# A change to a kernel

A Trainium2 kernel in raw Bass. Each change is traced through the code before it is run; then its result is given, and at the end why.

## The inputs

From the reference program:

~~~python
D_MODEL = 1024
BATCH = 1
SEQ = 256
DEPTH = 2
CHUNK = 64
N_MIXERS = 2
N_A_LAYERS = (DEPTH + 1) // 2
N_B_LAYERS = DEPTH // 2
N_VRES = max(N_B_LAYERS - 1, 0)
PLE_DIM = 256
D_FF = 2816
RMS_EPS = 1e-6
GMLP_BLOCK = 128
GMLP_WIDTH = 2 * D_MODEL
GMLP_GROUPS = 8
GMLP_GROUP_DIM = GMLP_WIDTH // GMLP_GROUPS
LN_EPS = 1e-5
RWKV_HEAD_DIM = 64
RWKV_HEADS = D_MODEL // RWKV_HEAD_DIM
DECAY_LORA = 64
AAA_LORA = 64
MV_LORA = 32
GATE_LORA = 160
GN_EPS = 64e-5
N_MIXERS_2 = 3
D_HEAD = 64
ROT_DIM = D_HEAD // 4
ROPE_THETA = 500000.0
NEG_INF = -1e30
N_NORMS = 8
A_PAIRS = ((128, 1), (512, 4), (2048, 16))
A_HEADS = 8
A_BLOCK = 64
B_HEADS = 16
B_KV_HEADS = 4
B_RADIUS = 128
B_BLOCK = 128
C_HEADS = 16
GRID_W = 64
NA_ROWS = 8
NA_COLS = 16
NA_QC = 16
NA_KC = 2 * NA_QC
_drawn_inputs = setup_inputs
def setup_inputs(seed=0):
    out = dict(first_inputs(seed))
    for name, value in second_inputs(seed + 1).items():
        if name != "x":
            out[name + "_2"] = value
    return out
def setup_inputs(seed=0):
    import zlib
    import numpy as np
    out = dict(_drawn_inputs(seed))
    spreads = {}
    factors = {'b_a0': 2.72, 'b_k_k': 8.0, 'b_sink_2': 8.0}
    for name, (base, spread) in spreads.items():
        noise = np.random.default_rng([zlib.crc32(name.encode()), seed]).standard_normal(out[name].shape)
        drawn = base * np.exp(spread * noise) if base else spread * noise
        out[name] = __import__('jax').numpy.asarray(drawn.astype(out[name].dtype))
    for name, factor in factors.items():
        out[name] = (out[name] * factor).astype(out[name].dtype)
    return out
~~~

## The kernel

This version passes the check below. Parts that the changes do not touch are left out, as marked.

~~~python
from contextlib import ExitStack
import numpy as np
import concourse.bass as bass
from concourse import mybir
F32 = mybir.dt.float32
F32R = mybir.dt.float32r
BF16 = mybir.dt.bfloat16
ALU = mybir.AluOpType
ACT = mybir.ActivationFunctionType
AX = mybir.AxisListType.X
P = 128
T = 2
S = T * P
# ... lines 14 to 28 left out
N_RAW = 3
N_W = 7
STAGES = (("ffn", 0, 0, 0), ("gmlp", 0, 0, 0), ("ffn", 0, 0, 1), ("ple", 0, 0, 0),
# ... lines 32 to 80 left out
    def up(self, *key, by=1):
        assert key not in self.now, (self.name, key)
        self.value += by
        self.now[key] = self.value
        return self.sem, by
    def restart(self):
        self.said, self.now, self.value = self.now, {}, 0
class On:
    def __init__(self, e, final):
        self.e, self.final, self.passed = e, final, {}
    def wait_ge(self, count, *key):
        if self.final:
            value = count.said[key]
            if self.passed.get(count.name, 0) < value:
                self.passed[count.name] = value
                self.e.wait_ge(count.sem, value)
    def wait_all(self, these):
        for count, *key in these:
            self.wait_ge(count, *key)
class Nothing:
    def then_inc(self, *a):
        return self
# ... lines 103 to 106 left out
    def activation(self, *a, **k):
        return self
    def tensor_tensor(self, *a, **k):
        return self
    def tensor_scalar(self, *a, **k):
        return self
    def scalar_tensor_tensor(self, *a, **k):
        return self
# ... lines 115 to 131 left out
        self.at, self.size, self.last = at, (k1 - k0) * n, last
class Layer:
    def __init__(self, nk, blocks, chunks, first, kc=4, pc=2, head=1, tail=1):
# ... lines 135 to 147 left out
        self.first = first
# ... lines 149 to 155 left out
def layers_of(A):
    layers, chunks = {}, []
    def add(n, name, nk, blocks, **k):
        first = sum(len(l.parts) for l in layers.values())
# ... lines 160 to 164 left out
    for n, (kind, block, layer, i) in enumerate(STAGES):
        if kind == "ffn":
            w13, w2 = (("ffn_w13", "ffn_w2"), ("ffn_wi_2", "ffn_wo_2"))[block]
# ... lines 168 to 181 left out
        elif kind == "dilated":
# ... lines 183 to 190 left out
        else:
            wg, wp = (("ple_w_gate", "ple_w_proj"), ("ple_gate_2", "ple_proj_2"))[block]
# ... lines 193 to 195 left out
class Net:
    def __init__(self, nc, A, out, ctx, stages):
# ... lines 198 to 200 left out
        self.last_part = sum(len(l.parts) for (n, _), l in self.layers.items() if n < stages)
        self.all_chunks = sum(1 for c in self.chunks if c[3] < self.last_part)
        def at(name, offset, shape, dt):
            return nc.alloc_sbuf_tensor_at(name, shape, dt, offset=BASE + offset)
# ... lines 205 to 210 left out
        self.GT = at("GT", o, [P, 2, P], F32)
# ... lines 212 to 222 left out
        self.XH = at("XH", o, [P, DK, S], F32R)
        self.XL = at("XL", o + 8192, [P, DK, S], F32R)
# ... lines 225 to 233 left out
        EO = o
# ... lines 235 to 241 left out
        PO = o
        self.PT = at("PT", o, [P, T, PD], F32)
        self.PH = at("PH", o + 2048, [P, PD // P, S], F32R)
        self.PL = at("PL", o + 4096, [P, PD // P, S], F32R)
        o += 6144
# ... lines 247 to 253 stand in the diff
        self.gYL = at("gYL", EO + 16384, [P, 16, S], F32R)
        self.gWR = [self.gW, at("gWR", EO + 28672, [P, 8, P], F32)]
        wide = [P, T, D]
        self.R = at("rR", EO, wide, F32)
        self.K = at("rK", EO + 8192, wide, F32)
# ... lines 259 to 281 left out
        first, second = (RO + ((c0 + i) % N_RAW) * 8192 for i in (1, 2))
# ... lines 283 to 318 left out
        def count(name):
            self.counts.append(Count(ctx.enter_context(nc.semaphore(name)), name))
            return self.counts[-1]
        self.d_raw = [count(f"d_raw{i}") for i in range(N_RAW)]
        self.d_first = count("d_first")
        self.d_bc = [count(f"d_bc{i}") for i in range(3)]
        self.d_h = [count(f"d_h{t}") for t in range(T)]
        self.d_g, self.d_ident, self.d_late, self.d_p = (count(f"d_{x}") for x in ("g", "ident", "late", "p"))
        self.d_out = count("d_out")
        self.d_one = {}
        for x in ("ws", "masks", "cum", "g1", "a1", "w1", "g2", "g2b0", "g2b1", "a2", "w2", "lnx0", "lnx1", "rk0", "rk1",
                  "dil", "dilrope", "gqa", "gqarope", "sink"):
# ... lines 331 to 338 stand in the diff
        self.sc, self.tanh, self.gate, self.gated = (count(x) for x in ("sc", "tanh", "gate", "gated"))
        self.hid_hi, self.hid_lo = count("hid_hi"), count("hid_lo")
        self.weighed, self.msum, self.rstd, self.resid = (count(x) for x in ("weighed", "msum", "rstd", "resid"))
        self.p_hi, self.p_lo, self.embedded, self.gated_e = (count(x) for x in ("p_hi", "p_lo", "embedded", "gated_e"))
        self.product = count("product")
        self.moved = count("moved")
        self.made = count("made")
        self.figured = count("figured")
        self.columns, self.used_columns, self.place = {}, 0, {}
        self.restart()
    def restart(self):
# ... lines 350 to 352 left out
        self.bank_busy = [[] for _ in range(8)]
        self.bc_busy = [[] for _ in range(3)]
        self.last_square = None
    def bank(self, i):
        return self.banks[i // 2][:, (i % 2) * 512:(i % 2) * 512 + 512]
# ... lines 358 to 364 left out
    def gains(self, n):
        kind, block, layer, i = STAGES[n]
        return block, (layer * 8 + NORM_IN[kind][i]) * DK
    def gain_out(self, n):
        kind, block, layer, i = STAGES[n]
        return self.A[("norm_g", "norm_g_2")[block]][layer, NORM_OUT[kind][i]]
    def follows(self, n):
        return n + 1 < len(STAGES) and STAGES[n + 1][0] != "rwkv"
    def pe_keep(self, pe, bank, count):
        for i in range(count):
# ... lines 375 to 382 left out
    def turn_bank(self, pe, key, *until):
        i = 6 + self.n_turns % 2
        self.n_turns += 1
        self.place["turn", key] = i
        return self.take_bank(pe, i, *until)
    def linear(self, pe, n, name, xh, xl, ready, until, during):
        layer = self.layers[n, name]
        step, pairs = 0, {}
        for t, p in layer.order:
# ... lines 392 to 397 left out
            hi = self.wh[p.j % N_W][:, 0:p.size].rearrange("p (k n) -> p k n", n=p.n)
            lo = self.wl[p.j % N_W][:, 0:p.size].rearrange("p (k n) -> p k n", n=p.n)
            pe.wait_ge(self.rounded, p.j)
            pe.wait_ge(self.left, p.j)
            for k in range(p.k0, p.k1):
                step += 1
                during(step)
                pe.wait_all(ready(k, t))
                a, b = xh[:, k, t * P:(t + 1) * P], xl[:, k, t * P:(t + 1) * P]
                h, l = hi[:, k - p.k0, :], lo[:, k - p.k0, :]
                pe.e.matmul(o, a, h, start=(k == 0), stop=False)
                pe.e.matmul(o, a, l, start=False, stop=False)
# ... lines 410 to 416 stand in the diff
            pe.wait_ge(self.resid, n - 1, t, b)
        for i in range(4):
            k = 4 * b + i
# ... lines 420 to 426 stand in the diff
        for i in range(2):
            for t in range(T):
                pe.wait_ge(self.gated, n, b, t)
                m = pe.e.transpose(bank[:, i * S + t * P:i * S + (t + 1) * P],
                                   hid[:, t * FB + i * P:t * FB + (i + 1) * P], self.ident[:, :])
        m.then_inc(*self.turned.up("hid", n, b))
    def pe_turn_next(self, pe, n, name, step):
        layer = self.layers[n, name]
        if self.follows(n) and n + 1 < self.n_stages and layer.tail == 4:
            if step == layer.steps - 2:
                self.pe_turn_x(pe, n + 1, 0, 0)
# ... lines 438 to 444 stand in the diff
            self.pe_turn_x(pe, n, 1, 1)
    def pe_start(self, pe):
        bank = self.turn_bank(pe, "gains", (self.consts, "gains"))
        pe.wait_ge(self.d_ident)
        pe.wait_ge(self.d_g)
        pe.e.transpose(bank[:, 0:P], self.TMP[:, 0, 0, 0:P], self.ident[:, :]).then_inc(*self.turned.up("gains"))
        for b in range(2):
            self.pe_turn_x(pe, 0, 0, b)
    def pe_late(self, pe):
        gs = self.TMP[:, 0, 0, :]
        bank = self.turn_bank(pe, "late", (self.consts, "late"))
# ... lines 456 to 459 left out
    def pe_turn_p(self, pe, n):
        bank = self.turn_bank(pe, ("p", n + 1), (self.p_hi, n + 1), (self.p_lo, n + 1))
# ... lines 462 to 467 left out
    def pe_ffn(self, pe, n):
        second = STAGES[n][3] == 1
        def up(step):
            if n == 0 and step == 4:
                pe.wait_all(self.bank_busy[1])
                self.pe_keep(pe, self.bank(1), 6)
            self.pe_turn_own(pe, n, step)
            if n == 0 and step == 30:
                self.pe_late(pe)
            if second and step == 40:
                self.pe_turn_p(pe, n)
            if step == 32:
                self.pe_turn_hidden(pe, n, 0)
            elif step >= 44 and (step - 44) % 16 == 0:
                self.pe_turn_hidden(pe, n, (step - 44) // 16 + 1)
# ... lines 483 to 486 left out
        self.linear(pe, n, "up", self.XH, self.XL, self.x_ready(n), lambda b, t: [(self.gated, n, b, t)], up)
        self.linear(pe, n, "out", self.AH, self.AL, lambda k, t: [(self.hid_hi, n, k // 2), (self.hid_lo, n, k // 2)],
                    lambda b, t: [(self.weighed, n, 1, t)], down)
    def pe_ple(self, pe, n):
        self.linear(pe, n, "embed", self.PH, self.PL, lambda k, t: [(self.p_hi, n), (self.p_lo, n)],
                    lambda b, t: [(self.embedded, n, b, t)], lambda step: self.pe_turn_own(pe, n, step))
        self.linear(pe, n, "out", self.XH, self.XL, self.x_ready(n), lambda b, t: [(self.tanh, n, b, t)],
# ... lines 494 to 499 left out
    def round(self, act, j):
# ... lines 501 to 505 left out
            act.wait_ge(self.used[1], j - N_W)
        act.e.activation(self.wh[j % N_W][:, 0:p.size], self.raw[p.chunk % N_RAW][:, p.at:p.at + p.size],
                         ACT.Copy).then_inc(*self.rounded.up(j))
    def square(self, act, x, total, *key):
        if self.last_square is not None:
# ... lines 511 to 520 stand in the diff
            if n == 0:
                act.wait_ge(self.d_h[t])
            else:
                act.wait_ge(self.resid, n - 1, t, b)
            self.square(act, self.H[:, t, b * 512:(b + 1) * 512], ss[:, b:b + 1], "x", n, t, b)
    def act_own(self, act, n, i):
# ... lines 527 to 531 left out
        own = STAGES[n][0] == "dilated"
# ... lines 533 to 540 left out
    def act_out(self, act, n):
# ... lines 542 to 544 left out
        for i, p in enumerate(layer.parts):
            tail = i - (len(layer.parts) - layer.tail)
            if STAGES[n][0] == "ffn" and i == 2:
# ... lines 548 to 568 left out
    def before_rwkv(self, n):
        return n + 1 < self.n_stages and STAGES[n + 1][0] == "rwkv"
    def goes_on(self, n):
        return self.follows(n) and n + 1 < self.n_stages
    def act_start(self, act):
        act.e.dma_start(self.ident[:, :], self.A["c_ident"]).then_inc(*self.d_ident.up(by=16))
        act.wait_ge(self.turned, "gains")
        act.e.activation(self.GT[:, 0, :], self.bank(self.place["turn", "gains"])[:, 0:P], ACT.Copy).then_inc(
            *self.consts.up("gains"))
# ... lines 578 to 584 left out
    def act_late(self, act):
        bank = self.bank(self.place["turn", "late"])
        act.wait_ge(self.turned, "late")
        act.e.activation(self.GT[:, 1, :], bank[:, 0:P], ACT.Copy).then_inc(*self.consts.up("gains2"))
        act.e.activation(self.MT[:, 0:56], bank[:, P:P + 56], ACT.Copy).then_inc(*self.consts.up("late"))
    def act_hidden(self, act, n, b):
        bank = self.bank(self.place["turn", ("hid", n, b)])
        act.wait_ge(self.turned, "hid", n, b)
        act.e.activation(self.AH[:, 2 * b:2 * b + 2, :], bank.rearrange("p (k s) -> p k s", k=2), ACT.Copy).then_inc(
            *self.hid_hi.up(n, b))
    def act_p(self, act, n):
        bank = self.bank(self.place["turn", ("p", n + 1)])
        act.wait_ge(self.turned, "p", n + 1)
        act.e.activation(self.PH[:, :, :], bank.rearrange("p (k s) -> p k s", k=2), ACT.Copy).then_inc(
            *self.p_hi.up(n + 1))
    def act_ffn(self, act, n):
        layer = self.layers[n, "up"]
        sc = self.cols(2 * T, "sc", n)
        for i, p in enumerate(layer.parts):
# ... lines 604 to 606 left out
            if STAGES[n][3] == 1 and i == 9:
# ... lines 608 to 613 left out
            if i % 4 == 3:
                b = i // 4
                for t in range(T):
# ... lines 617 to 620 left out
                    act.e.activation(self.att[b % 3][:, t * FB:(t + 1) * FB], self.pair((n, "up", b))[t][:, 0:FB],
                                     ACT.Tanh, scale=sc[:, t:t + 1]).then_inc(*self.tanh.up(n, b, t))
        self.act_out(act, n)
    def act_ple(self, act, n):
        layer = self.layers[n, "embed"]
        for i, p in enumerate(layer.parts):
# ... lines 627 to 630 left out
            for t in range(T):
                act.wait_ge(self.used[t], layer.end[i])
                act.wait_ge(self.resid, n - 1, t, 1)
                act.e.activation(self.TMP[:, t, i, 0:512], self.pair((n, "embed", i))[t], ACT.Copy).then_inc(
# ... lines 635 to 652 left out
    def act_gate(self, act, n, b, t):
# ... lines 654 to 660 left out
        act.e.activation(th[:, :], self.pair((n, "out", b))[t], ACT.Tanh, scale=hr[:, t:t + 1]).then_inc(
# ... lines 662 to 664 left out
    def leave(self, dve, j):
        if j >= self.last_part:
            return
        p = self.parts[j]
        dve.wait_ge(self.rounded, j)
# ... lines 670 to 698 stand in the diff
        if n and i == 0:
            self.dve_x(dve, n, 1)
            if self.goes_on(n - 1):
                self.leave(dve, self.layers[n - 1, "out"].parts[-1].j + N_W)
    def dve_weigh(self, dve, n, b, t, y):
        g = self.place["bc", ("gain", n)]
        dve.wait_ge(self.d_bc[g], "gain", n)
        if STAGES[n][0] != "ple":
# ... lines 707 to 729 left out
    def weight(self, n):
        kind = STAGES[n][0]
        return (0.5 if kind == "ple" else 1.0), (0.5 if kind == "ffn" else 1.0)
    def dve_out(self, dve, n):
        layer = self.layers[n, "out"]
        half = len(layer.parts) // 2
        first = len(layer.parts) - layer.tail
        for i, p in enumerate(layer.parts):
            if STAGES[n][0] == "ffn" and i == 2:
# ... lines 739 to 752 left out
                for p in layer.parts[first:first + 2]:
                    self.leave(dve, p.j + N_W)
        if self.before_rwkv(n):
            return
        for p in layer.parts[max(first, half):-1] if self.goes_on(n) else layer.parts[max(first, half):]:
# ... lines 758 to 765 stand in the diff
        self.leave(dve, 1)
        self.dve_x(dve, 0, 1)
        for j in range(2, N_W):
            self.leave(dve, j)
    def dve_hidden(self, dve, n, b):
        bank = self.bank(self.place["turn", ("hid", n, b)])
        hi, lo = (x[:, 2 * b:2 * b + 2, :] for x in (self.AH, self.AL))
        dve.wait_ge(self.hid_hi, n, b)
        dve.e.tensor_tensor(lo, bank.rearrange("p (k s) -> p k s", k=2), hi.bitcast(F32), ALU.subtract).then_inc(
            *self.hid_lo.up(n, b))
    def dve_p(self, dve, n):
        bank = self.bank(self.place["turn", ("p", n + 1)])
        dve.wait_ge(self.p_hi, n + 1)
        dve.e.tensor_tensor(self.PL[:, :, :], bank.rearrange("p (k s) -> p k s", k=2), self.PH[:, :, :].bitcast(F32),
                            ALU.subtract).then_inc(*self.p_lo.up(n + 1))
    def dve_ffn(self, dve, n):
        layer = self.layers[n, "up"]
        sc = self.cols(2 * T, "sc", n)
        for i, p in enumerate(layer.parts):
            self.dve_own(dve, n, i)
            if STAGES[n][3] == 1 and i == 9:
# ... lines 787 to 837 left out
    def rsqrt(self, pool, x, scale, eps, *key):
        pool.e.tensor_scalar(x, x, scale, eps, ALU.mult, ALU.add).then_inc(*self.rs.up("eps", *key))
# ... lines 840 to 849 left out
    def pool_gain(self, pool, n):
        i = self.spread(pool, self.gain_out(n), "gain", n)
        self.bc_busy[i] = [(self.weighed, n, 1, 1)]
    def pool_out(self, pool, n):
# ... lines 854 to 860 left out
        split = STAGES[n][0] == "dilated"
# ... lines 862 to 883 left out
    def pool_ffn(self, pool, n):
        _, block, layer, i = STAGES[n]
        rs, sc = self.cols(T, "rs", n), self.cols(2 * T, "sc", n)
        if i == 1:
            if n > 3:
                pool.wait_ge(self.turned, "p", self.before_p(n))
            pool.e.dma_start(self.PT[:, :, :], self.A[("p", "p_2")[block]][layer, 0].rearrange(
# ... lines 891 to 898 left out
    def before_p(self, n):
        return max(m + 1 for m in range(n) if STAGES[m][0] == "ffn" and STAGES[m][3] == 1)
# ... lines 901 to 907 left out
    def load(self, sp, c):
        src, k, n, _ = self.chunks[c]
        to = self.raw[c % N_RAW][:, 0:k * n].rearrange("p (k n) -> p k n", k=k)
# ... lines 911 to 914 left out
        if c == 0:
            to = to.rearrange("p k (s n) -> p k s n", s=2)
            for i, (k0, s) in enumerate(((0, 0), (0, 1), (2, 0), (2, 1))):
                signal = self.d_first.up(s, by=16) if k0 == 0 else self.d_raw[0].up(*(("half", 0), (0,))[s], by=16)
                sp.e.dma_start(to[:, k0:k0 + 2, s, :], src[:, k0:k0 + 2, s, :]).then_inc(*signal)
            return
        if len(src.shape) == 4:
            to = to.rearrange("p k (s n) -> p k s n", s=2)
            sp.e.dma_start(to[:, :, 0, :], src[:, :, 0, :]).then_inc(*self.d_raw[c % N_RAW].up("half", c, by=16))
            to, src = to[:, :, 1, :], src[:, :, 1, :]
        sp.e.dma_start(to, src).then_inc(*self.d_raw[c % N_RAW].up(c, by=16))
# ... lines 926 to 954 left out
    def pe_gmlp(self, pe, n):
        def during(step):
            self.pe_turn_own(pe, n, step)
            if step == 24:
                for q in range(2):
                    bank = self.turn_bank(pe, ("ws", q), (self.moved, "ws", q))
# ... lines 961 to 966 left out
            for c in range(3):
                if step == 16 * (5 + c) + (5, 2, 2)[c]:
                    self.pe_gmlp_mix(pe, c)
                turn = 16 * (5 + c) + (12, 10, 10)[c]
                if step in (turn, turn + 1):
# ... lines 972 to 993 left out
        bank = self.turn_bank(pe, ("y", q), (self.moved, "y", q), (self.made, "yl", q))
# ... lines 995 to 1001 left out
    def act_gmlp(self, act, n):
# ... lines 1003 to 1005 left out
        for i, p in enumerate(layer.parts):
            self.act_own(act, n, i)
            if i == 5:
                for q in range(2):
                    act.wait_ge(self.turned, "ws", q)
                    act.e.activation(self.gW[:, 4 * q:4 * q + 4, :], self.bank(self.place["turn", ("ws", q)]).rearrange(
                        "p (g i) -> p g i", g=4), ACT.Copy).then_inc(*self.moved.up("ws", q))
# ... lines 1013 to 1043 left out
    def act_gmlp_turned(self, act, c):
        for q in (2 * c, 2 * c + 1):
            act.wait_ge(self.turned, "y", q)
            act.e.activation(self.gYH[:, 2 * q:2 * q + 2, :], self.bank(self.place["turn", ("y", q)]).rearrange(
                "p (k s) -> p k s", k=2), ACT.Copy).then_inc(*self.moved.up("y", q))
# ... lines 1049 to 1079 left out
    def dve_gmlp_gated(self, dve, g2):
        bs, pair = self.MT[:, 48:56], self.pair(("mix", g2))
        dve.wait_ge(self.consts, "late")
# ... lines 1083 to 1090 left out
    def dve_gmlp_turned(self, dve, c):
        for q in (2 * c, 2 * c + 1):
            dve.wait_ge(self.moved, "y", q)
            dve.e.tensor_tensor(self.gYL[:, 2 * q:2 * q + 2, :], self.bank(self.place["turn", ("y", q)]).rearrange(
                "p (k s) -> p k s", k=2), self.gYH[:, 2 * q:2 * q + 2, :].bitcast(F32), ALU.subtract).then_inc(
# ... lines 1096 to 1142 left out
    def dve_rope(self, dve, x, heads, RP, TR, loads, key, free):
        for t in range(T):
# ... lines 1145 to 1150 left out
            for i, (y, z) in enumerate(((a, cs), (b, sn), (b, cs), (a, sn))):
                dve.e.tensor_tensor(tr[i], y, z, ALU.mult).then_inc(*self.made.up("turn", key, t, i))
            dve.wait_ge(self.made, "turn", key, t, 3)
            dve.e.tensor_tensor(a, tr[0], tr[1], ALU.subtract).then_inc(*self.made.up("turned0", key, t))
            dve.e.tensor_tensor(b, tr[2], tr[3], ALU.add).then_inc(*self.made.up("turned", key, t))
            free = [(self.made, "turned", key, t)]
    DIL_FIRST = 27
    def pe_dilated(self, pe, n):
        first = self.n_pairs
        def turn(b):
# ... lines 1161 to 1195 left out
        bank = self.turn_bank(pe, "rsp", (self.moved, "rsp"))
# ... lines 1197 to 1256 left out
    def act_dilated(self, act, n):
        layer = self.layers[n, "in"]
        rs = self.cols(T, "rsp", n)
        def take(b):
            for t in range(T):
                to = self.dVD[:, t, b - 6, :] if b >= 6 else self.TMP[:, t, b % 2, 0:512]
# ... lines 1263 to 1268 left out
                act.e.activation(to, self.pair((n, "in", b))[t], ACT.Copy, scale=rs[:, t:t + 1]).then_inc(
                    *self.moved.up("qkv", b, t))
        first, last = self.DIL_FIRST, len(layer.parts)
        for i, p in enumerate(layer.parts[:first]):
            self.act_own(act, n, i)
            if i == 1:
                act.e.activation(self.dCP[:, :].rearrange("p (c b) -> p c b", c=4), self.ident[:, :].rearrange(
                    "p (b c) -> p c b", c=4), ACT.Copy).then_inc(*self.moved.up("dcp"))
            if i == 3:
                act.wait_ge(self.product, "rsp")
                act.e.activation(rs, self.bank(self.place["turn", "rsp"])[:, 0:T], ACT.Copy).then_inc(
# ... lines 1280 to 1283 left out
        for k in range(first, last + 1):
# ... lines 1285 to 1293 left out
            if 1 <= i <= 8:
                for u in range(2):
                    act.wait_ge(self.turned, "dpt", i - 1)
                    act.e.activation(self.dPT[i - 1][:, u, :], self.bank(self.place["turn", ("dpt", i - 1, u)]),
                                     ACT.Copy).then_inc(*self.moved.up("dpt", i - 1, u))
        for t in range(T):
            act.wait_ge(self.product, "o", t)
            for e in range(2):
                act.e.activation(self.dil_out(self.XH, t, e), self.dil_sum(t, e), ACT.Copy).then_inc(
# ... lines 1303 to 1331 left out
    def dve_dilated(self, dve, n):
        layer = self.layers[n, "in"]
        loads = [(self.d_one["dilrope"],)]
        first, last = self.DIL_FIRST, len(layer.parts)
# ... lines 1336 to 1356 left out
        for t in range(T):
            for e in range(2):
                dve.wait_ge(self.moved, "o", t, e)
                dve.e.tensor_tensor(self.dil_out(self.XL, t, e), self.dil_sum(t, e), self.dil_out(self.XH, t, e).bitcast(F32),
                                    ALU.subtract).then_inc(*self.made.up("o", t, e))
# ... lines 1362 to 1399 left out
    def dve_dil_qk(self, dve, b):
        to = self.dQT if b < 3 else self.dKT
# ... lines 1402 to 1404 left out
            dve.e.tensor_copy(to[:, c:c + 2, :], self.bank(self.place["turn", ("qk", b, p)]).rearrange(
                "p (i s) -> p i s", i=2)).then_inc(*self.made.up("qk", b, p))
# ... lines 1407 to 1413 left out
    def pe_gqa(self, pe, n):
        first = self.n_pairs % 3
        def turn(b):
# ... lines 1417 to 1489 left out
        bank = self.take_bank(pe, k, (self.moved, "go", i), (self.made, "go", i))
# ... lines 1491 to 1497 left out
    def act_gqa(self, act, n):
        layer = self.layers[n, "in"]
        rs = self.cols(T, "rs", n)
        def take(b):
            to = self.qKT if b == 0 else self.qQT
            for p in (0, 2):
                act.wait_ge(self.turned, "gqk", b, p)
                c = p if b == 0 else 4 * (b - 1) + p
                act.e.activation(to[:, c:c + 2, :], self.bank(self.place["turn", ("gqk", b, p)]).rearrange(
                    "p (i s) -> p i s", i=2), ACT.Copy).then_inc(*self.moved.up("qk", b, p))
        for i, p in enumerate(layer.parts):
# ... lines 1509 to 1524 left out
            if i % 4 == 3:
                b = i // 4
                c = (2, 0, 1)[b]
                for t in range(T):
                    act.wait_ge(self.used[t], layer.end[b])
                    act.wait_ge(self.rs, n, T - 1)
                    act.e.activation(self.qQS[:, t, c * 512:(c + 1) * 512], self.pair((n, "in", b))[t], ACT.Copy,
                                     scale=rs[:, t:t + 1]).then_inc(*self.moved.up("gqkv", b, t))
# ... lines 1533 to 1546 left out
    def act_gqa_turned(self, act, i):
# ... lines 1548 to 1550 left out
        act.e.activation(self.qPT[i % 2][:, 1, :, :], self.bank(self.place["turn", ("gpt", i, 1)]).rearrange(
            "p (j n) -> p j n", n=P), ACT.Copy).then_inc(*self.moved.up("gpt", i))
    def act_gqa_out(self, act, i):
        kv, t = i // 2, i % 2
        act.wait_ge(self.product, "go", i)
        act.e.activation(self.XH[:, 2 * kv:2 * kv + 2, t * P:(t + 1) * P], self.bank(
            self.place["go", i])[:, 0:S].rearrange("p (a s) -> p a s", a=2), ACT.Copy).then_inc(*self.moved.up("go", i))
# ... lines 1558 to 1606 left out
        dve.e.tensor_copy(self.qPT[i % 2][:, 0, :, :], self.bank(self.place["turn", ("gpt", i, 0)]).rearrange(
            "p (j n) -> p j n", n=P)).then_inc(*self.made.up("gpt", i))
    def dve_gqa_out(self, dve, i):
        kv, t = i // 2, i % 2
        hi, lo = (x[:, 2 * kv:2 * kv + 2, t * P:(t + 1) * P] for x in (self.XH, self.XL))
        dve.wait_ge(self.moved, "go", i)
        dve.e.tensor_tensor(lo, self.bank(self.place["go", i])[:, 0:S].rearrange("p (a s) -> p a s", a=2),
                            hi.bitcast(F32), ALU.subtract).then_inc(*self.made.up("go", i))
    def dve_gqa_top(self, dve, n, i):
# ... lines 1616 to 1632 left out
        dve.e.tensor_tensor(es.rearrange("p (b a) -> p b a", b=2), sk, mx.rearrange("p (b a) -> p b a", b=2),
                            ALU.subtract).then_inc(*self.made.up("sink", i))
# ... lines 1635 to 1663 left out
        bank = self.turn_bank(pe, ("h", t, q), (self.made, "ht", t, q))
# ... lines 1665 to 1732 left out
    def act_normed(self, act, t):
        act.wait_ge(self.rs, "h", t)
        act.e.activation(self.hn[:, t, :], self.H[:, t, :], ACT.Copy, scale=self.cols(T, "hss")[:, t:t + 1]).then_inc(
            *self.moved.up("hn", t))
    def act_mixed(self, act, m, t, q):
        act.wait_ge(self.made, "mixed", m, t, q)
        act.e.activation(self.rwkv_input(m)[0][:, 4 * q:4 * q + 4, t * P:(t + 1) * P], self.mixed(m, t, q).rearrange(
            "p (k s) -> p k s", k=4), ACT.Copy).then_inc(*self.moved.up("xm", m, t, q))
    def act_rwkv_in(self, act, n):
# ... lines 1742 to 1748 left out
        for name, to in (("k", self.K), ("r", self.R), ("v", self.VV)):
            layer = self.layers[n, name]
            for i, p in enumerate(layer.parts):
# ... lines 1752 to 1758 left out
                if i % 4 == 3:
                    for t in range(T):
                        act.wait_ge(self.used[t], layer.end[p.b])
                        act.e.activation(to[:, t, p.b * 512:(p.b + 1) * 512], self.pair((n, name, p.b))[t], ACT.Copy).then_inc(
                            *self.moved.up(name, p.b, t))
    def act_beside_k(self, act, i):
# ... lines 1765 to 1771 left out
        if i == 7:
# ... lines 1773 to 1776 left out
            act.e.activation(th[0:32, 1, 0:S], self.bank(7)[0:32, 0:S], ACT.Tanh, scale=0.5).then_inc(
# ... lines 1778 to 1780 left out
            act.e.activation(th[0:32, 1, 0:S], th[0:32, 1, 0:S], ACT.Copy, scale=0.5, bias=0.5).then_inc(
# ... lines 1782 to 1798 left out
    def act_rates(self, act, b, t):
        for which, to in (("a", self.AA), ("w", self.LW)):
            x = to[:, t, b * 512:(b + 1) * 512]
            act.wait_ge(self.made, "sig", which, b, t)
            act.e.activation(x, x, ACT.Tanh, scale=0.5).then_inc(*self.moved.up("sig", which, b, t))
        for which, to, f in (("a", self.AA, 0.5), ("w", self.LW, -0.5 * EXP_HALF)):
            x = to[:, t, b * 512:(b + 1) * 512]
            act.wait_ge(self.moved, "sig", which, b, t)
            act.e.activation(x, x, ACT.Copy, scale=f, bias=f).then_inc(
                *self.moved.up("aa" if which == "a" else "lw", *(() if (b, t) == (1, 1) else (b, t))))
    def act_beside_v(self, act, i):
        if i == 0:
            self.act_rates(act, 1, 1)
        if 1 <= i < 5:
            b, t = divmod(i - 1, 2)
            act.wait_ge(self.product, "lora2", "g", b, t)
            act.e.activation(self.GG[:, t, b * 512:(b + 1) * 512], self.bank(6 + t), ACT.Copy).then_inc(
# ... lines 1816 to 1818 left out
    def act_decay(self, act, t, b, to):
# ... lines 1820 to 1826 left out
        act.e.activation(to[0], banks[0], ACT.Exp).then_inc(*self.moved.up("e1", t, b))
        act.e.activation(to[1], banks[0], ACT.Exp, scale=-1.0).then_inc(*self.moved.up("e2", t, b))
        act.wait_ge(self.product, "decay", t, b, 1)
        act.e.activation(to[2], banks[1], ACT.Exp).then_inc(*self.moved.up("decay", t, b))
# ... lines 1831 to 1835 left out
    def dve_turned_h(self, dve, n, t, q):
        HT, DX = self.HT, self.DX
        block, c = self.gains(n)
        g = self.GT[:, block, c + 4 * q:c + 4 * q + 4].unsqueeze(2).broadcast_to([P, 4, P])
        k, at = slice(4 * q, 4 * q + 4), t * P
        dve.wait_ge(self.turned, "h", t, q)
        dve.e.tensor_tensor(HT[:, k, at:at + P], self.bank(self.place["turn", ("h", t, q)]).rearrange("p (k s) -> p k s", k=4),
                            g, ALU.mult).then_inc(*self.made.up("ht", t, q))
# ... lines 1844 to 1847 left out
        first = max(at, 1)
        dve.e.tensor_tensor(DX[:, k, first:at + P], HT[:, k, first - 1:at + P - 1], HT[:, k, first:at + P],
                            ALU.subtract).then_inc(*self.made.up("dx", t, q))
    def dve_mix(self, dve, m, t, q):
        i = 4 * (1, 0, 2).index(m) + 2 * t + q if m < 2 else 0
        to, at = self.mixed(m, t, q).rearrange("p (k s) -> p k s", k=4), slice(t * P, (t + 1) * P)
        dve.wait_ge(self.made, "dx", t, q)
        dve.wait_ge(self.consts, "late")
# ... lines 1856 to 1868 left out
    def dve_mix_low(self, dve, m, t, q):
        hi, lo = (x[:, 4 * q:4 * q + 4, t * P:(t + 1) * P] for x in self.rwkv_input(m))
        dve.wait_ge(self.moved, "xm", m, t, q)
        dve.e.tensor_tensor(lo, self.mixed(m, t, q).rearrange("p (k s) -> p k s", k=4), hi.bitcast(F32),
                            ALU.subtract).then_inc(*self.made.up("xm", m, t, q))
# ... lines 1874 to 1880 left out
        first = self.layers[n, "k"].parts[0].j
# ... lines 1882 to 1899 left out
    def dve_mix_small(self, dve, which, k0, k1):
        m, to = {"g": (5, 0), "w": (3, 1), "a": (4, 0)}[which]
# ... lines 1902 to 1934 left out
        for part, (which, to) in enumerate((("a", self.AA), ("w", self.LW))):
# ... lines 1936 to 1984 left out
    def dve_unit(self, dve, t):
# ... lines 1986 to 1988 left out
        dve.e.tensor_tensor(self.per_head(KK[:, t, :]), self.per_head(KK[:, t, :]),
                            inv.unsqueeze(2).broadcast_to([P, NH, HD]), ALU.mult).then_inc(*self.made.up("unitk", t))
# ... lines 1991 to 1993 left out
        c, at = slice(h * 512, (h + 1) * 512), 64 + 16 * t + 8 * h
# ... lines 1995 to 2000 left out
    def dve_decay(self, dve, t, b, es):
        c = slice(b * 512, (b + 1) * 512)
        R, K, AA, KK = (x[:, t, c] for x in (self.R, self.K, self.AA, self.KK))
# ... lines 2004 to 2067 left out
    def scan_steps(self):
# ... lines 2069 to 2083 left out
        side = {1: [("state", 1), ("bonus", 0, 0), ("bonus", 0, 1)], 2: [("yo", 0)], 3: [("centre", 0, 0)],
                4: [("square", 0, 0), ("centre", 0, 1)], 5: [("var", 0, 0), ("square", 0, 1), ("gain", 0, 0)]}
# ... lines 2086 to 2088 left out
        steps += [("fin", 1, 0), ("var", 0, 1), ("gain", 0, 1), ("fin", 1, 1), ("scale", 0, 0), ("add", 0, 0),
                  ("scale", 0, 1), ("add", 0, 1), ("seen", 2), ("turn", 0, 0), ("turn", 0, 1), ("state", 2)]
        return steps
    SCAN_TAIL = (("seen", 3), ("part", 6), ("yo", 1), ("centre", 1, 0), ("square", 1, 0), ("centre", 1, 1), ("var", 1, 0),
                 ("square", 1, 1), ("gain", 1, 0), ("var", 1, 1), ("gain", 1, 1), ("scale", 1, 0), ("add", 1, 0),
                 ("scale", 1, 1), ("turn", 1, 0), ("add", 1, 1), ("turn", 1, 1))
    SCAN_BESIDE = {2: (("seen", 3), ("yo", 1)), 13: (("turn", 1, 0),), 17: (("turn", 1, 1),)}
# ... lines 2096 to 2107 left out
    def pe_rwkv_scan(self, pe, n):
# ... lines 2109 to 2116 left out
        self.linear(pe, n, "out", self.XH, self.XL, lambda k, t: [(self.moved, "ro", t, k // 4), (self.made, "ro", t, k // 4)],
                    lambda b, t: [(self.weighed, n, 1, t)], during)
    def pe_scan(self, pe, kind, *a):
# ... lines 2120 to 2137 left out
        elif kind == "turn":
# ... lines 2139 to 2145 left out
    def pe_scan_decays(self, pe, i):
        bank, _ = self.scan_pair(pe, ("scl", i), (self.moved, "scl", i))
# ... lines 2148 to 2162 left out
    def pe_scan_gram(self, pe, t, o):
# ... lines 2164 to 2173 left out
        for i, name in enumerate(("lm", "kr")):
            banks = self.scan_pair(pe, (name, t, o), (self.made, name, t, o))
            for r in range(4):
                for e, x in self.UNITS:
                    h, toks = self.HALF[x], slice(e * HD, e * HD + HD)
                    m = pe.e.matmul(banks[x][self.HALF[e], r * P:(r + 1) * P].rearrange("p (i n) -> p i n", i=2),
                                    B[h, r, i, toks], A[h, 4 * o + r, 0:2, toks], start=True, stop=True)
# ... lines 2181 to 2187 stand in the diff
        for r in range(4):
            for e, x in self.UNITS:
                h, at = self.HALF[e], (2 * r + x) * HD
                m = pe.e.matmul(banks[e][h, at:at + HD], self.KR0[o][h, r, x, :], self.VV[h, t, self.scan_head(o, r, x)],
                                start=True, stop=True)
        m.then_inc(*self.product.up("krv", t, o))
    def pe_scan_level_a(self, pe, t, o, lv):
        L, Y = self.sL[o], self.sY[o]
        bank, _ = self.scan_pair(pe, ("x", t, o, lv), (self.moved, "x", t, o, lv))
# ... lines 2197 to 2238 left out
        S = self.sS[c % 2]
# ... lines 2240 to 2299 left out
    def pe_scan_turn_out(self, pe, t, q):
        bank = self.turn_bank(pe, ("ro", t, q), (self.moved, "ro", t, q), (self.made, "ro", t, q))
# ... lines 2302 to 2306 left out
    def act_rwkv_scan(self, act, n):
        act.wait_ge(self.used[1], self.layers[n, "v"].end[1])
        act.wait_ge(self.made, "kd", 1)
        for kind, *a in self.scan_steps() + list(self.SCAN_TAIL):
            if kind == "tt":
# ... lines 2312 to 2315 left out
                act.e.activation(self.TT01[t][:, 4 * o:4 * o + 4, :, :].rearrange("p r i n -> p i r n"),
                                 self.scan_banks("tt", t, o, 0).rearrange("p (i r n) -> p i r n", i=2, r=4),
                                 ACT.Copy).then_inc(*self.moved.up("tt", t, o))
# ... lines 2319 to 2321 left out
            elif kind == "level_a":
# ... lines 2323 to 2326 left out
                act.e.activation(self.sX[o][:, :, :], self.scan_banks("x", t, o, lv)[:, 0:512].rearrange(
                    "p (r n) -> p r n", r=4), ACT.Copy).then_inc(*self.moved.up("x", t, o, lv))
            elif kind == "fin":
                t, o = a
                act.wait_ge(self.product, "bt", t, o)
                act.e.activation(self.TT01[t][:, 4 * o:4 * o + 4, 0, :].rearrange("p r (e n) -> p e r n", e=2),
                                 self.scan_banks("bt", t, o).rearrange("p (e c) -> p e c", e=2)[:, :, 0:256].rearrange(
                                     "p e (r n) -> p e r n", r=4), ACT.Copy).then_inc(*self.moved.up("bt", t, o))
                self.act_scan_halves(act, "sa0", "sa0", t, o)
            elif kind == "yo" and a == [0]:
                t, = a
                act.wait_ge(self.product, "yo", t)
                for o in range(2):
                    to = self.R[:, t, o * 512:(o + 1) * 512].rearrange("p (r x n) -> p x r n", r=4, x=2)
                    act.e.activation(to, self.scan_banks("yo", t).rearrange("p (x r n) -> p x r n", x=2, r=8)[
                        :, :, 4 * o:4 * o + 4, :], ACT.Copy).then_inc(*self.moved.up("yo", t, o))
# ... lines 2343 to 2355 left out
            elif kind == "turn":
                t, q = a
                act.wait_ge(self.turned, "ro", t, q)
                act.e.activation(self.XH[:, 4 * q:4 * q + 4, t * P:(t + 1) * P], self.bank(
                    self.place["turn", ("ro", t, q)]).rearrange("p (k s) -> p k s", k=4), ACT.Copy).then_inc(
                    *self.moved.up("ro", t, q))
        self.act_out(act, n)
    def act_scan_halves(self, act, of, to, t, o):
        act.wait_ge(self.product, of, t, o)
        for e in range(2):
            h = self.HALF[e]
            act.e.activation(self.sA[t][h, 4 * o:4 * o + 4, :, :].rearrange("p r x n -> p (r x n)"),
                             self.scan_banks(of, t, o)[h, e * 512:(e + 1) * 512], ACT.Copy).then_inc(
                *self.moved.up(to, t, o, e))
    def dve_rwkv_scan(self, dve, n):
        dve.wait_ge(self.d_one["masks"])
        for kind, *a in self.scan_steps() + list(self.SCAN_TAIL):
# ... lines 2373 to 2415 left out
            elif kind == "turn":
                t, q = a
                hi, lo = (x[:, 4 * q:4 * q + 4, t * P:(t + 1) * P] for x in (self.XH, self.XL))
                dve.wait_ge(self.moved, "ro", t, q)
                dve.e.tensor_tensor(lo, self.bank(self.place["turn", ("ro", t, q)]).rearrange("p (k s) -> p k s", k=4),
                                    hi.bitcast(F32), ALU.subtract).then_inc(*self.made.up("ro", t, q))
# ... lines 2422 to 2449 left out
        S, N = self.sS[c % 2], self.sS[(c + 1) % 2]
# ... lines 2451 to 2474 left out
    def dve_scan_norm(self, dve, kind, t, h):
# ... lines 2476 to 2478 left out
        x, sq, at = self.R[:, t, c], self.K[:, t, c], 16 * t + 8 * h
        mean, var = self.rSM[:, 128 + at:136 + at], self.rSM[:, 160 + at:168 + at]
        if kind == "centre":
# ... lines 2482 to 2492 left out
            dve.e.tensor_tensor(x.rearrange("p (r x n) -> p r x n", r=4, x=2), y, mean.rearrange(
                "p (r x) -> p r x", x=2).unsqueeze(3).broadcast_to([P, 4, 2, HD]), ALU.subtract).then_inc(
# ... lines 2495 to 2513 left out
    def pool_rwkv_scan(self, pool):
        pool.wait_ge(self.d_one["masks"])
        for kind, *a in self.scan_steps() + list(self.SCAN_TAIL):
            if kind == "gram":
# ... lines 2518 to 2523 left out
                pool.e.tensor_copy(self.sY[o][:, :, :, :].rearrange("p r x n -> p (r x) n"), self.rMK[:, 3, :].unsqueeze(
                    1).broadcast_to([P, 8, HD])).then_inc(*self.figured.up("yinit", t, o))
            elif kind == "bonus":
# ... lines 2527 to 2534 left out
                pool.e.tensor_tensor(self.per_head(bn), self.per_head(self.VV[:, t, c]), self.rSM[:, at:at + 8].unsqueeze(
                    2).broadcast_to([P, 8, HD]), ALU.mult).then_inc(*self.figured.up("bonus", t, h))
# ... lines 2537 to 2617 left out
def program(nc, A, out, stages=len(STAGES)):
    with ExitStack() as ctx:
# ... lines 2620 to 2623 left out
        block = ctx.enter_context(nc.Block())
# ... lines 2625 to 2650 left out
~~~

## The check

Each version is built for the chip and then run in the instruction-level simulator with its race detector on. The run must end, and the outputs must be finite and agree with the reference within bounds. A version can fail by a data race, a semaphore race, a deadlock, NaN or inf, wrong values, a read of memory that it has not written, or a refusal by the build. The simulator fills memory that was never written with NaN and refuses most reads of bytes that still belong to an earlier tile.

## Change 1, to the kernel above

~~~diff
--- before.py
+++ after.py
@@ -247,7 +247,6 @@
         self.MT = at("MT", o, [P, 64], F32)
         self.AH = at("AH", EO, [P, FF // P, S], F32R)
         self.AL = at("AL", EO + FF // P * S * 4, [P, FF // P, S], F32R)
-        self.CT = [at(f"CT{i}", EO + 54784 + 2048 * i, [P, 4, P], F32) for i in range(2)]
         self.gU = at("gU", EO + 32768, [P, T, 2048], F32)
         self.gW = at("gW", EO + 32768 + 16384, [P, 8, P], F32)
         self.gYH = at("gYH", EO, [P, 16, S], F32R)
@@ -331,8 +330,7 @@
             self.d_one[x] = count(f"d_{x}")
         self.rounded, self.left = count("rounded"), count("left")
         self.used = [count(f"used{t}") for t in range(T)]
-        self.turned, self.x_scaled, self.x_hi, self.x_lo = (
-            count(x) for x in ("turned", "x_scaled", "x_hi", "x_lo"))
+        self.turned, self.x_hi, self.x_lo = (count(x) for x in ("turned", "x_hi", "x_lo"))
         self.squared, self.rs = count("squared"), count("rs")
         self.neg = count("neg")
         self.consts = count("consts")
@@ -410,7 +408,7 @@
                 m = pe.e.matmul(o, b, h, start=False, stop=(k == layer.nk - 1))
             m.then_inc(*self.used[t].up(p.j))
     def pe_turn_x(self, pe, n, t, b):
-        bank = self.turn_bank(pe, ("x", n, t, b), (self.x_scaled, n, t, b))
+        bank = self.turn_bank(pe, ("x", n, t, b), (self.x_lo, n, t, 4 * b + 3))
         if n == 0:
             pe.wait_ge(self.d_h[t])
         else:
@@ -420,7 +418,7 @@
             m = pe.e.transpose(bank[:, i * P:(i + 1) * P], self.H[:, t, k * P:(k + 1) * P], self.ident[:, :])
         m.then_inc(*self.turned.up("x", n, t, b))
     def x_ready(self, n):
-        return lambda k, t: [(self.x_hi, n, t, k // 4), (self.x_lo, n, t, k // 4)]
+        return lambda k, t: [(self.x_hi, n, t, k), (self.x_lo, n, t, k)]
     def pe_turn_hidden(self, pe, n, b):
         bank = self.turn_bank(pe, ("hid", n, b), (self.hid_hi, n, b), (self.hid_lo, n, b))
         hid = self.att[b % 3]
@@ -438,7 +436,7 @@
             if step == layer.steps - 1:
                 self.pe_turn_x(pe, n + 1, 0, 1)
     def pe_turn_own(self, pe, n, step):
-        first = 6 if n else 2
+        first = 2 if n == 0 else 8 if STAGES[n - 1][0] == "ple" else 6
         if step == first:
             self.pe_turn_x(pe, n, 1, 0)
         if step == first + 1:
@@ -511,10 +509,19 @@
             act.wait_ge(self.squared, *self.last_square)
         act.e.activation(self.JUNK[:, 0:x.shape[-1]], x, ACT.Square, accum_out=total).then_inc(*self.squared.up(*key))
         self.last_square = key
+    def x_parts(self, n, t, k):
+        block, c = self.gains(n)
+        turned = self.bank(self.place["turn", ("x", n, t, k // 4)])[:, (k % 4) * P:(k % 4 + 1) * P]
+        to = [x[:, k, t * P:(t + 1) * P] for x in (self.XH, self.XL)]
+        if STAGES[n][0] == "dilated":
+            turned = turned.rearrange("p (b c) -> p c b", c=4)
+            to = [x.rearrange("p (c b) -> p c b", c=4) for x in to]
+        return turned, self.GT[:, block, c + k:c + k + 1], *to
     def act_x_hi(self, act, n, t, b):
-        act.wait_ge(self.x_scaled, n, t, b)
-        act.e.activation(self.XH[:, 4 * b:4 * b + 4, t * P:(t + 1) * P], self.CT[b][:, :, :], ACT.Copy).then_inc(
-            *self.x_hi.up(n, t, b))
+        act.wait_ge(self.turned, "x", n, t, b)
+        for k in range(4 * b, 4 * b + 4):
+            turned, gain, hi, _ = self.x_parts(n, t, k)
+            act.e.activation(hi, turned, ACT.Copy, scale=gain).then_inc(*self.x_hi.up(n, t, k))
     def act_norm(self, act, n, t):
         ss = self.cols(2, "ss", n, t)
         for b in range(2):
@@ -670,29 +677,15 @@
         self.wait_raw(dve, p)
         dve.e.tensor_tensor(self.wl[j % N_W][:, 0:p.size], self.raw[p.chunk % N_RAW][:, p.at:p.at + p.size],
                             self.wh[j % N_W][:, 0:p.size].bitcast(F32), ALU.subtract).then_inc(*self.left.up(j))
-    def dve_x_scale(self, dve, n, t, b):
-        block, c = self.gains(n)
-        bank = self.bank(self.place["turn", ("x", n, t, b)])
-        g = self.GT[:, block, c + 4 * b:c + 4 * b + 4].unsqueeze(2).broadcast_to([P, 4, P])
-        dve.wait_ge(self.consts, "gains" if block == 0 else "gains2")
+    def dve_x_lo(self, dve, n, t, b):
+        dve.wait_ge(self.consts, "gains" if self.gains(n)[0] == 0 else "gains2")
         dve.wait_ge(self.turned, "x", n, t, b)
-        if t == 1:
-            dve.wait_ge(self.x_lo, n, 0, b)
-        if STAGES[n][0] == "dilated":
-            dve.e.tensor_tensor(self.CT[b][:, :, :].rearrange("p k (c b) -> p k c b", c=4), bank.rearrange(
-                "p (k b c) -> p k c b", k=4, c=4),
-                self.GT[:, block, c + 4 * b:c + 4 * b + 4].unsqueeze(2).unsqueeze(2).broadcast_to([P, 4, 4, 32]),
-                ALU.mult).then_inc(*self.x_scaled.up(n, t, b))
-            return
-        dve.e.tensor_tensor(self.CT[b][:, :, :], bank.rearrange("p (k s) -> p k s", k=4), g, ALU.mult).then_inc(
-            *self.x_scaled.up(n, t, b))
-    def dve_x_lo(self, dve, n, t, b):
-        hi, lo = (x[:, 4 * b:4 * b + 4, t * P:(t + 1) * P] for x in (self.XH, self.XL))
-        dve.wait_ge(self.x_hi, n, t, b)
-        dve.e.tensor_tensor(lo, self.CT[b][:, :, :], hi.bitcast(F32), ALU.subtract).then_inc(*self.x_lo.up(n, t, b))
+        for k in range(4 * b, 4 * b + 4):
+            turned, gain, hi, lo = self.x_parts(n, t, k)
+            dve.wait_ge(self.x_hi, n, t, k)
+            dve.e.scalar_tensor_tensor(lo, turned, gain, hi.bitcast(F32), ALU.mult, ALU.subtract).then_inc(
+                *self.x_lo.up(n, t, k))
     def dve_x(self, dve, n, t):
-        for b in range(2):
-            self.dve_x_scale(dve, n, t, b)
         for b in range(2):
             self.dve_x_lo(dve, n, t, b)
     def dve_own(self, dve, n, i):
@@ -758,8 +751,6 @@
             self.leave(dve, p.j + N_W)
     def dve_start(self, dve):
         dve.e.memset(self.NEG[:, :], -0.5).then_inc(*self.neg.up())
-        for b in range(2):
-            self.dve_x_scale(dve, 0, 0, b)
         self.dve_x_lo(dve, 0, 0, 0)
         self.leave(dve, 0)
         self.dve_x_lo(dve, 0, 0, 1)
@@ -2181,7 +2172,7 @@
             m.then_inc(*self.product.up(name, t, o))
     def pe_scan_krv(self, pe, t, o):
         banks = self.scan_pair(pe, ("krv", t, o), (self.moved, "rh", t, o, 1))
-        if (t, o) in ((0, 1), (1, 0)):
+        if o == 1:
             self.pe_keep(pe, banks[0], 6 - t)
         pe.wait_ge(self.made, "kr0", t, o)
         pe.wait_ge(self.moved, "v", 1, 1)
~~~

### Trace

1. Hunks in order.
- `CT0`/`CT1` (2 x 2048 bytes per partition) go.
- Semaphore `x_scaled` goes; `turned`, `x_hi`, `x_lo` stay.
- `pe_turn_x`: the turn bank (6 or 7) is released by `(x_lo, n, t, 4*b+3)` instead of `x_scaled`.
- `x_ready`: keys change from `k // 4` to `k`.
- `pe_turn_own`: first step is 2 for n = 0, 8 after a ple stage, else 6.
- New `x_parts`: a [P, 128] PSUM slice, a [P, 1] gain in `GT`, and `XH`/`XL` slices.
- `act_x_hi`: four ScalarE copies from PSUM with `scale=gain`, one increment each.
- `dve_x_scale` goes; `dve_x_lo` becomes four `scalar_tensor_tensor` instructions reading PSUM, `GT` and `XH`.
- `dve_x` and `dve_start` drop their scale calls.
- `pe_scan_krv`: warm-up matmuls run when `o == 1`, instead of at (0,1) and (1,0).

2. `CT` and `x_scaled` removal. The printed uses of both were in `pe_turn_x`, `act_x_hi`, `dve_x_scale` and `dve_x_lo`, all rewritten. The removed `if t == 1: dve.wait_ge(self.x_lo, n, 0, b)` protected only the reuse of `CT[b]`, so it goes with its buffer. SBUF use does not grow.

3. Arithmetic and operand legality. For k = 5, b = 1: bank columns 128..255, gain column c + 5, `XH[:, 5, t*P:(t+1)*P]`. High is round(turned * gain), low is turned * gain - high, as formerly. For dilated, both sides are viewed as [P, 4, 32] with the same (c b) order. The VectorE instruction has one PSUM tensor input, one SBUF tensor input and an SBUF pointer scalar. The SBUF operands start at partition 0, and the output is 4-byte in SBUF. Legal.

4. Semaphore keys. `up(n, t, k)` covers k = 0..3 for b = 0 and k = 4..7 for b = 1, so no key repeats. Eight waits per t are met by eight increments from one engine each, in queue order. An unseen wait using the old key (n, t, 1) would now mean k = 1; none is printed.

5. Does the later bank release make a cycle at the start? Turns: "gains" takes bank 6, x(0,0,0) bank 7, x(0,0,1) bank 6. x(0,1,0) at step 2 takes bank 7 and waits `x_lo(0,0,3)`; x(0,1,1) at step 3 takes bank 6 and waits `x_lo(0,0,7)`. VectorE gives `dve_x_lo(0,0,0)`, `leave(0)`, `dve_x_lo(0,0,1)`, which need the high parts and `rounded` 0. `round` waits on `used` only for j of at least N_W = 7. No cycle is visible.

6. Does step 8 come too late after a ple stage? `during(step)` runs before `ready(k, t)`. If two four-k parts for t = 0 come first, t = 1 begins at step 9: x(n,1,0) was issued at step 8, x(n,1,1) at step 9 before the wait. The part order is left out, so nothing more can be said.

7. `pe_scan_krv`. With o = 1, five or six dummy matmuls go to `banks[0]` after `scan_pair` took it, and the real ones follow with `start=True` on the same queue. The body of `pe_keep` is partly left out; the printed lines show no hazard.

8. Who writes `GT` before ScalarE reads it as `scale`? `act_start` writes `GT[:, 0, :]` by an ACTIVATE with `.then_inc(*self.consts.up("gains"))`. `act_x_hi` then waits only for `self.turned, "x", n, t, b`. VectorE waits for `consts` "gains" in `dve_x_lo`; ScalarE does not. The old ScalarE path waited for `x_scaled`, which VectorE raised only after its own wait for `consts`, so the deleted wait carried this order.

9. Does the wait on `turned` carry it through TensorE? x(0,0,1) takes bank 6, whose release is `(self.consts, "gains")`, so TensorE has seen the gains by then. But x(0,0,0) takes bank 7, never used before, and its transposes wait only for `d_h[0]` and the earlier identity and gain loads. Its `turned` value of 2 can arrive while the ACTIVATE writing `GT` is unfinished. So the reads of `GT[:, 0, c:c+4]` for k = 0..3 have no semaphore ordering them after the write.

10. Does one queue order them? The Trainium skill's VectorE page reports a ScalarE accumulator output read stale when used as the next ScalarE instruction's `scale` with no wait, so in-order issue does not make such a read safe. The printed code agrees: `square` waits on `squared` before rewriting `JUNK`, and `act_rates` waits on `moved` before its second pass. Seven lines of `act_start` are left out; a wait there for something later could close the gap, but the old code gave no reason for one.

11. Gains of the second block. `act_late` raises "gains2" before "late"; the late bank is released by "late", and later turns take that bank. Later `turned` waits therefore carry the order. This place closes.

12. PSUM access by two engines. For b = 0, ScalarE issues k = 0, 1, 2, 3 on one bank. VectorE starts k = 0 after `x_hi(n, t, 0)`, while ScalarE may be reading k = 1 in the same bank, on all four quadrants. Nothing orders `x_lo` for k against `x_hi` for k + 1. The skill's PSUM page states that ScalarE and VectorE reads of one bank and quadrant at once raise `PSUM_COLLISION`, reads against reads and disjoint columns included. Formerly VectorE alone read this bank, and `dve_hidden` reads its bank only after the whole ScalarE copy is done. So this is a new unordered pair, repeated wherever `act_x_hi` and `dve_x_lo` read the same turn bank.

13. `XH`/`XL` overwrites. The old path also began from `turned`, so their order against earlier TensorE reads is as before, now at finer grain.

14. Weighing. Deadlock and wrong layouts are not shown. Two unordered pairs stand: the `GT` write against the first `scale` reads, met first, at stage 0; and the ScalarE and VectorE reads sharing a turn bank, met in the same first group. Both are data races. What could save the version is a wait in the unseen lines of `act_start` together with a detector that lets reads share a bank. The forecast is a data race.

Verdict before the run: it fails with a data race (chance of passing: 34 in 100).

### Result

The version failed with a data race.

~~~text
RaceCondition: Single-core race (core 0)
READ(GT_52) without proper synchronization with prior op WRITE(GT_52) which is Activation instruction #2, but this READ is only synchronized with Activation instructions through #0.
Prior Instruction I-16075 : ACT Activation wait:S[turned]>=1 out=[dt.float32@GT_52_set:[[256, 128], [1, 128]]] in=[dt.float32@bank3_set:[[1024, 128], [1, 128]], 0, 1, 0] func=ActivationFunctionType.Copy  update:S[consts]++1
Current Instruction I-16077 : ACT Activation wait:S[turned]>=2 out=[dt.float32r@XH_71_set:[[2048, 128], [1, 128]]] in=[dt.float32@bank3_set+512:[[1024, 128], [1, 128]], 0, dt.float32@GT_52_set:[[256, 128], [1, 1]], 0] func=ActivationFunctionType.Copy  update:S[x_hi]++1
~~~

## Trying a fix

Steps 8 and 9 found it: I-16075 writes `GT_52` and raises `consts`; I-16077 reads it as `scale` after only `turned>=2`. `act_x_hi` needs the wait that `dve_x_lo` has. Choosing between "gains" and "gains2" there covers both blocks.

~~~diff
--- before.py
+++ after.py
@@ -519,4 +519,5 @@
         return turned, self.GT[:, block, c + k:c + k + 1], *to
     def act_x_hi(self, act, n, t, b):
+        act.wait_ge(self.consts, "gains" if self.gains(n)[0] == 0 else "gains2")
         act.wait_ge(self.turned, "x", n, t, b)
         for k in range(4 * b, 4 * b + 4):
~~~

The wait puts every `scale` read behind the completed write of its `GT` block. ScalarE issues the "gains" write before the first `act_x_hi`; the old chain through VectorE needed the same counts, so no cycle is expected. No memory is added. The main risk is a hidden fault: the shared PSUM reads of step 12 stay unordered and may be reported next, and left-out lines could hold another race. A pass is the likelier outcome. Chance of passing: 80 in 100.

The patched version failed with a data race.

~~~text
PsumBankConflict: PSUM bank conflict (core 0): DVE READ(bank3) and the earlier Activation READ(bank3) both use PSUM bank 7, partitions 0-31, and nothing orders them: the earlier instruction is Activation instruction #6 and engine DVE is only synchronized with Activation instructions through #3. Two engines may not access one 2048-byte PSUM bank within the same 32-partition quadrant at the same time, reads included and whether or not their bytes overlap (here partitions 0-127 on Activation and 0-127 on DVE): the bank is one single-ported RAM per partition and the hardware does not arbitrate. On trn2 the NEFF runs to completion and NRT reports TRAINIUM_NC_ERROR_TYPE_PSUM_COLLISION (NRT_EXEC_COMPLETED_WITH_ERR, code 1004), a colliding read can return corrupted data and a colliding Activation or DVE write is mostly dropped; measured for every pairing of a PE write, an Activation read or write and a DVE read or write in one block, clean across quadrants and across banks. Order the two with a semaphore wait, or put them on different banks. (neuron-cc's scheduler fences such pairs, in a pas
~~~

### A second try, on top of the first

The first fault is gone: the `GT_52` report no longer appears, and the conflict it hid shows, which step 12 found. x(0,0,0) sits in bank 7. Counted from the `GT` write as Activation instruction #2, its four `act_x_hi` reads are #3 to #6. `dve_x_lo` waits only for `x_hi` of k = 0, which is #3, before VectorE reads that bank, so #6, the read for k = 3, may still run. The message is cut after its advice. The repair can place all four ScalarE reads before the first VectorE read. One wait for `x_hi` at `4 * b + 3` before the loop does so, since ScalarE raises the count in order; it also covers the four waits in the loop. Release by `x_lo` at `4 * b + 3` keeps TensorE out until both have read. `dve_hidden`, `dve_p` and `dve_gmlp_turned` already wait for the whole copy.

~~~diff
--- before.py
+++ after.py
@@ -682,7 +682,7 @@
         dve.wait_ge(self.consts, "gains" if self.gains(n)[0] == 0 else "gains2")
         dve.wait_ge(self.turned, "x", n, t, b)
+        dve.wait_ge(self.x_hi, n, t, 4 * b + 3)
         for k in range(4 * b, 4 * b + 4):
             turned, gain, hi, lo = self.x_parts(n, t, k)
-            dve.wait_ge(self.x_hi, n, t, k)
             dve.e.scalar_tensor_tensor(lo, turned, gain, hi.bitcast(F32), ALU.mult, ALU.subtract).then_inc(
                 *self.x_lo.up(n, t, k))
~~~

With the wait ahead of the loop, no ScalarE read of a turn bank can overlap a VectorE read of it, in any stage. The four `act_x_hi` copies need nothing from `dve_x_lo` of the same group, so no cycle arises, and the key is raised once per group. No memory or semaphore is added. What remains is a third fault in left-out lines, or in the moved `pe_keep` of `pe_scan_krv`; nothing printed shows one, so a pass is likely. Chance of passing: 88 in 100.

The patched version passed the check.

The pass confirms that the two waits together satisfy the checker; the patched version was not run on a chip. The patch cures both faults. The first wait was tried alone and removed the `GT` report; the second was run only together with it. Given up is VectorE's start on k = 0 while ScalarE is still at k = 1 to 3 of the same bank, which was itself the conflict. The finer `x_ready` keys remain. No other printed place needs mending.

## Why change 1 failed

Two rules decide the case. By the first message, one engine's queue does not order a read after a write. Before the change, `act_x_hi` read `CT` and not `GT`, and it waited for `x_scaled`, which VectorE raised after its own wait for `consts`. After the change it reads `GT` itself as `scale`, with a wait for `turned` alone.

By the second message, two engines may not access one PSUM bank in the same quadrant at once, reads included. Before the change only VectorE read the turn bank of a normalized input; ScalarE read `CT`.

The chip may be exposed to the first fault too. The Trainium skill's VectorE page reports a ScalarE accumulator output read stale as the next operation's `scale` without a semaphore. Here the writer is an ordinary ACTIVATE output, so stale gains are possible by analogy; this was not run on a chip. For the second fault, the message reports the collision as measured on trn2.

The trace in hindsight. Steps 8 to 10 decided the first failure: the missing `consts` wait, the `turned` value of 2, and no order from the queue. The report also settles the doubt over the unseen lines of `act_start`: no wait there closes the gap.

Steps 6 and 7 rested on left-out lines, as they said.

Step 12 decided the second failure. The first run stopped at `GT`, and the conflict showed once that race was gone. It also settles a doubt of step 14: the detector does not let two engines' unordered reads share a bank in the same 32-partition quadrant. The first try forecast a pass although it left this pair in place, and its run bore out step 12 instead.

To carry over. When a change deletes an intermediate instruction on another engine and its semaphore, list every wait that semaphore carried indirectly, and check each operand the surviving engine now reads itself, including a pointer `scale` written earlier on its own queue. Where two engines now access the same PSUM bank in the same 32-partition quadrant, by reads or by writes, check also that a semaphore wait orders the two.
